# A change to a kernel

A Trainium2 kernel in raw Bass. Each change is traced through the code before it is run; then its result is given, and at the end why.

## The inputs

From the reference program:

~~~python
D_MODEL = 1024
BATCH = 1
SEQ = 256
DEPTH = 2
GRID_W = 64
HEAD_DIM = 64
N_HEADS_TOTAL = D_MODEL // HEAD_DIM
GROUP_HEADS = N_HEADS_TOTAL // 4
GROUP_KV_HEADS = GROUP_HEADS // 2
GQA_GROUP = GROUP_HEADS // GROUP_KV_HEADS
MIX_WIDTH = 4 * GROUP_HEADS * HEAD_DIM
ROPE_THETA = 10000.0
NORM_EPS = 1e-6
Q_BLOCK = 128
NEG_INF = -1e30
NA_WIN_ROWS = 8
NA_WIN_COLS = 16
MLA_Q_RANK = D_MODEL // 4
MLA_KV_RANK = D_MODEL // 8
MLA_NOPE = HEAD_DIM
MLA_ROPE = HEAD_DIM // 2
MLA_V = HEAD_DIM
SW_WINDOW = 128
D_FF = 2816
CONV_W = 3
SPLIT_SIZES = (
    GROUP_HEADS * HEAD_DIM, GROUP_HEADS * HEAD_DIM, GROUP_HEADS * HEAD_DIM,
    MLA_Q_RANK, MLA_KV_RANK, MLA_ROPE,
    GROUP_HEADS * HEAD_DIM, GROUP_KV_HEADS * HEAD_DIM, GROUP_KV_HEADS * HEAD_DIM,
    GROUP_HEADS * HEAD_DIM, GROUP_KV_HEADS * HEAD_DIM, GROUP_KV_HEADS * HEAD_DIM,
)
IN_COLS = sum(SPLIT_SIZES)
HEAD_DIM_2 = D_MODEL // 16
SB_HEADS = 6
ML_HEADS = 6
SG_GROUPS = 4
IN_WIDTH = sum(IN_SIZES)
def setup_inputs(seed=0):
    out = dict(first_inputs(seed))
    for name, value in second_inputs(seed + 1).items():
        if name != "x":
            out[name + "_2"] = value
    return out
def setup_inputs(seed=0):
    import zlib
    import numpy as np
    out = dict(_drawn_inputs(seed))
    spreads = {}
    factors = {'mla_q_gain': 2.866,
     'ax_q_gain': 3.139,
     'ax_k_gain': 3.065,
     'sw_sink': 8.0,
     'conv_b': 4.167,
     'norm1_g_2': 4.338,
     'sb_qn_g_2': 8.0,
     'sb_kn_g_2': 8.0,
     'ml_conv_b_2': 8.0,
     'ml_i_b_2': 64.0,
     'sg_vn_g_2': 8.0,
     'sg_b_2': 8.0,
     'out_g_2': 5.346,
     'norm2_g_2': 8.0}
    for name, (base, spread) in spreads.items():
        noise = np.random.default_rng([zlib.crc32(name.encode()), seed]).standard_normal(out[name].shape)
        drawn = base * np.exp(spread * noise) if base else spread * noise
        out[name] = jnp.asarray(drawn.astype(out[name].dtype))
    for name, factor in factors.items():
        out[name] = (out[name] * factor).astype(out[name].dtype)
    return out
~~~

## The kernel

This version passes the check below. Parts that the changes do not touch are left out, as marked.

~~~python
from collections import namedtuple
from contextlib import ExitStack
import numpy as np
import concourse.bass as bass
from concourse import mybir
F32 = mybir.dt.float32
F32R = mybir.dt.float32r
BF16 = mybir.dt.bfloat16
U32 = mybir.dt.uint32
ALU = mybir.AluOpType
ACT = mybir.ActivationFunctionType
AX = mybir.AxisListType.X
# ... lines 13 to 15 left out
D = 1024
KD = D // P
L = 2
HD = 64
# ... lines 20 to 31 left out
NH6 = 6
# ... lines 33 to 47 left out
CONST2, NCONST2 = plan_of([("strict_big", P), ("causal_big", P), ("pick", NH6 * P)])
def build(nc, a, out, dbg=None, blocks=(1, 2)):
    with ExitStack() as ctx:
        sb = lambda name, shape, dt=F32: ctx.enter_context(nc.sbuf_tensor(name, shape, dt))
        X = sb("X", [P, NT, D])
        CON = sb("CON", [P, NCONST])
        ZERO = sb("ZERO", [P, 512], BF16)
        STAT = sb("STAT", [P, 192])
# ... lines 56 to 62 left out
        bank = [ctx.enter_context(nc.psum_tensor(f"bank{i}", [P, 512], F32)) for i in range(8)]
# ... lines 64 to 69 left out
        def S(name):
            if name not in semaphores:
                semaphores[name] = nc.alloc_semaphore(name, row_loaded[-1].num + 1 + len(semaphores))
                numbers_used.add(semaphores[name].num)
            return semaphores[name]
# ... lines 75 to 78 left out
        def view(ap, *dims, off=0):
            return bass.AP(ap.tensor, ap.offset + off, [list(ap.ap[0])] + [list(d) for d in dims])
# ... lines 81 to 109 left out
        def pool_rstd(pool, ss, scale, n):
            nc.gpsimd.tensor_scalar(ss, ss, scale, EPS, ALU.mult, ALU.add)
            pool.drain()
            shape = [c for _, c in list(ss.ap)[1:]]
            h = view(HALF[:, 0:n], *([(shape[1], shape[0]), (1, shape[1])] if len(shape) == 2 else [(1, n)]))
            return nc.gpsimd.tensor_tensor(ss, ss, h, ALU.pow)
        UNITS, UNIT_N = 8, 2 * 512
        def rope(dve, x1, x2, y1, y2, cos, sin, t1, t2):
            tt = nc.vector.tensor_tensor
            dve.drain()
            tt(t1, x1, cos, ALU.mult)
            tt(t2, x2, sin, ALU.mult)
            dve.drain()
            tt(y1, t1, t2, ALU.subtract)
            dve.drain()
            tt(t1, x2, cos, ALU.mult)
            tt(t2, x1, sin, ALU.mult)
            dve.drain()
            return tt(y2, t1, t2, ALU.add)
# ... lines 129 to 133 left out
        def post_norm(turn, done, out_bank, gain, gain_sem, mg, junk):
            tag = "post"
            before, before_x = 2 * NT * turn, NT * turn
            ss, rstd = STAT[:, 112:116], STAT[:, 116:118]
            def act(act):
                act.wait_ge(*done)
                for t in range(NT):
                    for n in range(2):
                        if n == 1:
                            act.wait_ge(S(tag + "_scaled"), before + 2 * t + 1)
                        nc.scalar.activation(junk[:, 2 * t + n, :], out_bank[t][n][:, :], ACT.Square, scale=D ** -0.5,
                                             accum_out=ss[:, 2 * t + n:2 * t + n + 1]).then_inc(S(tag + "_squares"), 1)
            def pool(pool):
                for t in range(NT):
                    pool.wait_ge(S(tag + "_squares"), before + 2 * t + 2)
                    nc.gpsimd.tensor_scalar(rstd[:, t:t + 1], ss[:, 2 * t:2 * t + 1], ss[:, 2 * t + 1:2 * t + 2], EPS,
# ... lines 150 to 175 left out
        def pre_norm(tag, x_ready, l, which, xn, banks_read=None, first=4, turn=0, late=False):
            ss = STAT[:, 120:122]
# ... lines 178 to 180 left out
            def act_squares(act):
                for t in range(NT):
                    if x_ready:
                        act.wait_ge(*x_ready(t))
                    nc.scalar.activation(xn[:, t, :], X[:, t, :], ACT.Square, scale=D ** -0.5,
                                         accum_out=ss[:, t:t + 1]).then_inc(S(tag + "_squares"), 1)
# ... lines 187 to 190 left out
            def pool(pool):
                for t in range(NT):
                    pool.wait_ge(S(tag + "_squares"), before_t + t + 1)
                    nc.gpsimd.tensor_scalar(ss[:, t:t + 1], ss[:, t:t + 1], EPS, None, ALU.add)
                    pool.drain()
                    nc.gpsimd.tensor_tensor(ss[:, t:t + 1], ss[:, t:t + 1], HALF[:, 0:1], ALU.pow
                                            ).then_inc(S(tag + "_rstd"), 1)
            def dve_scale(dve):
                for t in range(NT):
                    dve.wait_ge(S(tag + "_rstd"), before_t + t + 1)
                    nc.vector.tensor_scalar(xn[:, t, :], X[:, t, :], ss[:, t:t + 1], None, ALU.mult
# ... lines 202 to 226 left out
            return stage(act_squares=act_squares, act_high=act_high, pool=pool, dve_scale=dve_scale, dve_low=dve_low,
                         pe=pe, pe_by_columns=pe_by_columns, rstd=ss, rstd_ready=(S(tag + "_rstd"), before_t + NT), low=lambda k: (S(tag + "_lo"), before_k + max(2, k + 1)))
# ... lines 229 to 272 left out
        def gated_ffn(tag, l, at, x_low):
# ... lines 274 to 292 left out
            def load_down(sp, j, s):
                sp.dma_start(arena(down_raw_at + s * 1024, D), a["w_down"][l, bass.ds(j * P, P), :]
# ... lines 295 to 471 left out
        def first_layers():
# ... lines 473 to 491 left out
            mixed_at = take(NT * D)
# ... lines 493 to 501 left out
            xn = shaped(post_gain_at + 2 * D, NT, D)
# ... lines 503 to 505 left out
            mix_post = arena(post_gain_at, D)
            ffn_post = arena(post_gain_at + D, D)
# ... lines 508 to 510 left out
            out_chunks = [(n, 512) for n in range(0, D, 512)]
# ... lines 512 to 527 left out
            def mixing(l):
# ... lines 529 to 598 left out
                def act(act):
# ... lines 600 to 608 left out
                    def lat_squares():
                        act.drain()
                        for t in range(NT):
                            nc.scalar.activation(junk, z[:, t, B_CQ:B_CQ + 256], ACT.Square, accum_out=ssB[:, t:t + 1])
                            act.drain()
                            last = nc.scalar.activation(junk[:, 0:128], z[:, t, B_CKV:B_CKV + 128], ACT.Square,
# ... lines 615 to 662 left out
                    for n in range(UNITS, n_units):
# ... lines 664 to 677 left out
                        if (c, k) == (3, 7):
                            act.drain()
                            nc.scalar.activation(c_in, cqk, ACT.Square).then_inc(s_("ax_squares"), 1)
# ... lines 681 to 698 left out
                def dve(dve):
                    tt = nc.vector.tensor_tensor
# ... lines 701 to 729 left out
                    def axial_sums():
                        dve.wait_ge(s_("ax_squares"), 1)
                        nc.vector.reduce_sum(ssC, view(c_in, (384, NT), (HD, 6), (1, HD)), AX).then_inc(s_("ax_sums"), 1)
                    def axial_scaled():
# ... lines 734 to 736 left out
                        tt(view(sq, (384, NT), (HD, 6), (1, HD)), view(cqk, (IN1, NT), (HD, 6), (1, HD)),
                           view(ssC, (6, NT), (1, 6), (0, HD)), ALU.mult)
                        dve.drain()
                        tt(c_in, sq, view(ax_gain, (0, NT), (1, 384)), ALU.mult)
# ... lines 741 to 745 left out
                    def low_parts(g0, g1):
                        for g in range(g0, g1):
                            n = groups[g][1]
                            dve.wait_ge(s_("qk_hi"), g + 1)
                            tt(qk_lo[0:n, g, :], bank[g % 4][0:n, 0:T], qk_hi[0:n, g, :], ALU.subtract
                               ).then_inc(s_("qk_lo"), 1)
                    def scaled(h):
# ... lines 753 to 765 left out
                        last = nc.vector.tensor_reduce(nmax[:, h, :], s, AX, ALU.max, negate=True)
# ... lines 767 to 941 left out
            def feeding(l):
# ... lines 943 to 954 left out
                def sp(sp):
                    sp.wait_ge(*mixed.all_scores)
                    sp.dma_start(mix_post, a["mix_post_gain"][l:l + 1, :].broadcast_to([P, D])
# ... lines 958 to 961 left out
                    sp.dma_start(ffn_post, a["ffn_post_gain"][l:l + 1, :].broadcast_to([P, D])
# ... lines 963 to 1065 left out
        def second_layers(ring):
            HEADS_AT, WQ_AT, XN_AT, KEYS_AT, GATES_AT, WORK_AT = 16384, 24576, 32768, 34816, 36864, 38688
            SLOTS_AT = ([UNIT_AT + s * 2 * D for s in (0, 1)] + [HEADS_AT + s * 2 * D for s in range(4)]
                        + [RING_AT + s * 2 * D for s in range(4)] + [UNIT_AT + s * 2 * D for s in (2, 3)])
            slot = [arena(at, 2 * D) for at in SLOTS_AT]
# ... lines 1071 to 1073 left out
            heads_at = region(HEADS_AT, *[6 * T] * 4, NT * 384, NT * NH6 * 65, T, 4)
            sb_hi, sb_lo, ml_hi, ml_lo = [view(parts(at, 6 * T), (T, 6), (1, T)) for at in heads_at[0:4]]
            sbv = shaped(heads_at[4], NT, 384)
            vaug = shaped(heads_at[5], NT, NH6, 65)
            m_row, m_rows = ARENA[0:NH6, heads_at[6]:heads_at[6] + T], arena(heads_at[6], T)
# ... lines 1079 to 1085 left out
            xn = shaped(XN_AT, NT, D)
# ... lines 1087 to 1090 left out
            uv = shaped(uv_at, NT, 512)
            ycat_at, og_at, ml0_at, zs1_at, lg1_at, ml1_at = region(WORK_AT, D, NT * 384, 768, 1024, 1024, 1024)
            ycat = arena(ycat_at, D)
            og = shaped(og_at, NT, 384)
            sbg = arena(zs1_at, 768)
            def row(i):
                return m_row if i == 5 else ARENA[0:NH6, row_at + i * T:row_at + (i + 1) * T]
            acol = view(STAT[:, 64:76], (6, NT), (1, 6))
            ecol = view(STAT[:, 80:92], (6, NT), (1, 6))
            in_to = [("rows", z[:, :, 0:384]), ("rows", z[:, :, 384:768]), ("turned", 0),
                     ("rows", z[:, :, ML_IF:ML_IF + 268]), ("rows", og), ("turned", 2),
# ... lines 1102 to 1107 left out
            def load_params(sp, l):
                one = lambda name, n: a[name][l:l + 1, :].broadcast_to([P, n])
                sp.dma_start(ifb[0:NH6, :], a["ml_if_b"][l, :, :]).then_inc(S("mix2_params"), 16)
# ... lines 1111 to 1116 left out
            def mixing_in(l, ring):
# ... lines 1118 to 1125 left out
                uvv = view(uv[:, 0:1, 256:257], (512, NT), (HD, 4), (1, HD))
                uvf = uv[:, :, 256:512]
# ... lines 1128 to 1149 left out
                def act_take(act, c):
# ... lines 1151 to 1154 left out
                    if c == n_chunks - 1:
                        act.wait_ge(S("vaug_ones"), 1)
                        nc.scalar.mul(d0[:, 0], view(out_bank(c, 0)[:, 0:1], (HD, NH6), (1, HD)), rstd[:, 0:1]
# ... lines 1158 to 1176 left out
                def dve_take_last(dve):
# ... lines 1178 to 1180 left out
                    nc.vector.tensor_scalar(in_chunks[c][3][:, 1], view(out_bank(c, 1)[:, 0:1], (HD, NH6), (1, HD)),
# ... lines 1182 to 1195 left out
                def act(act, attend):
                    for n in range(UNITS, n_units):
# ... lines 1198 to 1203 left out
                        if (c, k) == (3, 2):
                            act.drain()
                            nc.scalar.activation(sqf, z[:, :, 0:768], ACT.Square, scale=HD ** -0.5
                                                 ).then_inc(S("sb_squares"), 1)
# ... lines 1208 to 1216 left out
                        if (c, k) == (8, 3):
                            act.drain()
                            nc.scalar.activation(uv, z[:, :, SG_UV:SG_UV + 512], ACT.Gelu_apprx_tanh)
                            act.drain()
                            nc.scalar.activation(vsq_f, uvf, ACT.Square).then_inc(S("sgv_squares"), 1)
                        if (c, k) == (8, 6):
                            nc.scalar.activation(og, og, ACT.Sigmoid)
# ... lines 1224 to 1242 left out
                def dve(dve, attend):
                    tt, stt = nc.vector.tensor_tensor, nc.vector.scalar_tensor_tensor
# ... lines 1245 to 1256 left out
                    for n in range(UNITS, n_units):
# ... lines 1258 to 1279 left out
                        if (c, k) == (4, 0):
                            dve.wait_ge(S("sb_squares"), 1)
                            nc.vector.reduce_sum(ss12, sq12, AX).then_inc(S("sb_sums"), 1)
                        if (c, k) == (4, 6):
                            dve.wait_ge(S("if_turned"), 1)
                            nc.vector.tensor_scalar(row(0), bank[7][0:NH6, 0:T], ifb[0:NH6, 0:1], None, ALU.add)
                            nc.vector.tensor_scalar(row(1), bank[7][0:NH6, T:2 * T], ifb[0:NH6, 1:2], None, ALU.add
                                                    ).then_inc(S("f_ready"), 1)
                        if (c, k) == (4, 7):
                            dve.wait_ge(S("sb_rstd"), 1)
                            tt(sq12, sbqk, view(ss12, (12, NT), (1, 12), (0, HD)), ALU.mult)
                        if (c, k) == (5, 0):
                            dve.drain()
                            tt(sqf, sqf, view(sbg, (0, NT), (1, 768)), ALU.mult).then_inc(S("sb_ready"), 1)
# ... lines 1294 to 1299 left out
                        if (c, k) == (6, 6):
                            dve.drain()
                            tt(row(0), row(0), row(4), ALU.subtract)
# ... lines 1303 to 1306 left out
                        if (c, k) == (8, 5):
                            dve.drain()
                            tt(row(6), row(4), row(5), ALU.add).then_inc(S("m_ready"), 1)
                        for g in sb_lows.get((c, k), ()):
                            sb_low(dve, g)
                        if (c, k) == (8, 6):
                            dve.wait_ge(S("sgv_squares"), 1)
                            nc.vector.reduce_sum(ss4, vsq, AX).then_inc(S("sgv_sums"), 1)
# ... lines 1315 to 1330 left out
                        if (c, k) == (9, 6):
                            dve.wait_ge(S("ml_sigmoid"), 1)
                            tt(qkm, qkm, sgm, ALU.mult).then_inc(S("ml_silu"), 1)
# ... lines 1334 to 1338 left out
                    tt(ml_lo, qkm, ml_hi, ALU.subtract).then_inc(S("ml_low"), 1)
# ... lines 1340 to 1357 left out
                def pe(pe, attend):
                    def turn_if():
                        pe.wait_ge(S("in2_taken_act"), 4)
                        for side in range(2):
                            for t in range(NT):
                                last = nc.tensor.transpose(bank[7][0:NH6, side * T + t * P:side * T + (t + 1) * P],
                                                           z[:, t, ML_IF + side * NH6:ML_IF + (side + 1) * NH6], ident)
# ... lines 1365 to 1372 left out
                    def turn_cols():
                        pe.wait_ge(S("em_ready"), 1)
                        id6 = ident[0:NH6, 0:NH6]
# ... lines 1376 to 1433 left out
            groups_until = [2, 5]
# ... lines 1435 to 1437 left out
            SB_OUT, ML_OUT, SG_OUT = bank[2], bank[3], bank[0]
            y_bank = (bank[2], bank[3])
            q_bank, key_bank = bank[6], bank[7]
            zs = [arena(XN_AT + j * 384, 384) for j in range(2)] + [arena(at, 512) for at in (zs1_at, zs1_at + 512, HT_AT + 2 * D)]
            lg = [arena(XN_AT + 768 + j * 384, 384) for j in range(2)] + [arena(at, 512) for at in (lg1_at, lg1_at + 512, HT_AT + 2 * D + 512)]
            mlw = [arena(ml0_at + j * 384, 384) for j in range(2)] + [arena(at, 512) for at in (ml1_at, ml1_at + 512, HT_AT + 2 * D + 1024)]
            yT = [shaped(HT_AT + t * 2 * D, KD, P) for t in range(NT)]
# ... lines 1445 to 1448 left out
            coef, root_junk = STAT[:, 160:166], STAT[:, 166:167]
            xss, x_rstd = STAT[:, 108:112], STAT[:, 112:114]
            HT = [shaped(HT_AT + t * 2 * D, KD, P) for t in range(NT)]
            wq_at = [WQ_AT + h % 4 * 2 * D for h in range(PH)]
            wq_at[4:6] = [UNIT_AT + s * 2 * D for s in (2, 3)]
            gain_row = arena(HT_AT + D, D)
# ... lines 1455 to 1470 left out
            choices = [choice(XN_AT + D, HT_AT + 7 * 512), choice(WORK_AT, WORK_AT + 1008)]
# ... lines 1472 to 1482 left out
            def mixing_out(l, ring, next_loads):
# ... lines 1484 to 1510 left out
                def of_heads(ap, n, step=HD):
                    return view(ap, (step, n), (1, HD))
# ... lines 1513 to 1629 left out
                def gates(pe):
# ... lines 1631 to 1633 left out
                    for t in range(NT):
                        for g in range(SGG):
                            last = mm(SG_OUT[:, (t * SGG + g) * HD:(t * SGG + g + 1) * HD], sgw[:, g, :],
                                      uv[:, t, 256 + g * HD:256 + (g + 1) * HD], start=True, stop=True)
                    last.then_inc(S("sg_gate"), 1)
                def gated(dve):
                    dve.wait_ge(S("sg_gate"), 1)
                    for g in range(SGG):
                        u = uv[:, :, g * HD:(g + 1) * HD]
# ... lines 1643 to 1653 left out
                def load_wq(sp, h):
                    sp.dma_start(shaped(wq_at[h], 2, D),
# ... lines 1656 to 1659 left out
                def sp(sp):
# ... lines 1661 to 1666 left out
                    sp.dma_start(gain_row, a["norm2_g_2"][l:l + 1, :].broadcast_to([P, D])
# ... lines 1668 to 1681 left out
                def pool(pool):
# ... lines 1683 to 1687 left out
                    for i, (t, c) in enumerate(rows):
                        if i == 2:
                            pool.wait_ge(S("sb_values"), N_GROUPS)
                            pool.wait_ge(S("ml_values"), N_GROUPS)
# ... lines 1692 to 1712 left out
                def pe(pe):
# ... lines 1714 to 1723 left out
                    def ml_values(j):
# ... lines 1725 to 1727 left out
                        values(ML_OUT, 65, j, mlw[j], lambda kb, h: vaug[:, kb, h, :]).then_inc(S("ml_values"), 1)
                    def sb_values(j):
# ... lines 1730 to 1735 left out
                        values(SB_OUT, HD, j, lg[j], lambda kb, h: sbv[:, kb, h * HD:(h + 1) * HD]
                               ).then_inc(S("sb_values"), 1)
                    def turn_y(t):
                        pe.wait_ge(S("y_scaled"), t + 1)
                        for k in range(KD):
                            last = nc.tensor.transpose(y_bank[k // 4][:, k % 4 * P:(k % 4 + 1) * P],
                                                       ycat[:, k * P:(k + 1) * P], ident)
# ... lines 1743 to 1765 left out
                    def queries(s):
# ... lines 1767 to 1774 left out
                        for side in range(2):
                            w = shaped(wq_at[h] + side * D, KD, P)
                            for k in range(KD):
                                if len(ts) == NT:
                                    to, x = q_bank[:, side * T:(side + 1) * T], view(HT[0][:, k, :], (2 * D, NT), (1, P))
                                    to = view(to, (P, NT), (1, P))
                                else:
                                    at = side * T + ts[0] * P
                                    to, x = q_bank[:, at:at + P], HT[ts[0]][:, k, :]
                                last = mm(to, w[:, k, :], x, start=(k == 0), stop=(k == KD - 1), skip_group_check=True)
                        last.then_inc(S("q_filled"), 1)
                    def key_scores(s):
                        h, ts = steps[s]
                        pe.wait_ge(S("keys_loaded"), 16)
                        pe.wait_ge(S("q_taken"), s + 1)
                        if s >= 1:
                            pe.wait_ge(S("sc_taken"), s)
                        for side in range(2):
                            for t in ts:
                                last = mm(key_bank[:, (2 * side + t) * P:(2 * side + t + 1) * P], q_ring[s % 2][:, side, t, :],
                                          keysT[:, h, side, :], start=True, stop=True, skip_group_check=True)
                        last.then_inc(S("sc_filled"), 1)
                    def add_row(i):
                        t, c = rows[i]
                        pe.wait_ge(S("diagonals_waiting"), 1)
                        nc.tensor.sem_inc(S("diagonals_waiting"), -1)
                        for n in range(2):
                            last = mm(row_banks[t][n][:, :], diag[i % N_DIAG],
                                      slot[slot_of[i]][:, D + n * 512:D + (n + 1) * 512],
                                      start=(c == 0), stop=(c == NPICK - 1), skip_group_check=True)
                        last.then_inc(S("row_used"), 1)
                    sb_scores(pe, 2)
                    sb_values(0)
                    sb_values(1)
                    ml_values(0)
                    ml_values(1)
                    ml_rows(pe, 2)
                    ml_rows(pe, 3)
                    turn_y(0)
                    suffix_sums(pe, 2)
                    suffix_sums(pe, 3)
                    out(0, 0)
                    out(0, 1)
                    ml_scores(pe, 2)
                    turn_x(0)
                    sb_scores(pe, 4)
                    queries(0)
                    ml_rows(pe, 4)
                    key_scores(0)
                    suffix_sums(pe, 4)
                    ml_values(2)
                    sb_values(2)
                    sb_values(3)
                    ml_scores(pe, 4)
                    ml_values(3)
                    ml_values(4)
                    sb_values(4)
                    queries(1)
                    key_scores(1)
                    turn_y(1)
                    out(1, 0)
                    out(1, 1)
                    def rows_in_a_loop(i0, count):
                        with nc.tensor.Fori(0, count):
                            for i in range(i0, i0 + SLOTS):
                                add_row(i)
                    looped = [(132, 10)]
                    inside = [i for i0, count in looped for i in range(i0, i0 + count * SLOTS)]
                    for i in range(len(rows)):
                        for i0, count in looped:
                            if i == i0:
                                rows_in_a_loop(i0, count)
                        if i in inside:
                            continue
                        add_row(i)
                        if i in step_after_row:
                            queries(step_after_row[i])
                        if i - 4 in step_after_row:
                            key_scores(step_after_row[i - 4])
                        if i == TURN_ROW:
# ... lines 1855 to 1869 stand in the diff
                    def root_ahead():
                        nc.scalar.activation(root_junk, HALF[:, 2:3], ACT.Sqrt, scale=-1.0)
                    def take_y(t):
                        act.wait_ge(S("y_turned"), 2 * t + 1)
                        for k in range(4):
                            last = nc.scalar.mul(yT[t][:, k, :], y_bank[0][:, k * P:(k + 1) * P], gain(k))
                        last.then_inc(S("yT_act"), 1)
                    def x_squares(t):
                        for c in range(2):
                            act.wait_ge(S("x_added"), 2 * t + c + 1)
                            cols = slice(c * 512, (c + 1) * 512)
                            nc.scalar.activation(xn[:, t, cols], X[:, t, cols], ACT.Square, scale=D ** -0.5,
                                                 accum_out=xss[:, 2 * t + c:2 * t + c + 1]).then_inc(S("x_squares"), 1)
                    def take_x(t):
                        act.wait_ge(S("x_turned"), 2 * t + 1)
                        for k in range(4):
                            last = nc.scalar.mul(HT[t][:, k, :], out_banks[t][0][:, k * P:(k + 1) * P], x_gain(k))
                        last.then_inc(S("ht_act"), 1)
                    def take_queries(s):
                        ts = steps[s][1]
                        act.wait_ge(S("q_filled"), s + 1)
                        if s >= 2:
                            act.wait_ge(S("sc_filled"), s - 1)
                        t0, n = ts[0], len(ts)
                        nc.scalar.copy(q_ring[s % 2][:, :, t0:t0 + n, :], view(q_bank[:, t0 * P:t0 * P + 1], (T, 2), (P, n), (1, P))
                                       ).then_inc(S("q_taken"), 1)
                    def take_scores(s):
                        h, ts = steps[s]
                        act.wait_ge(S("sc_filled"), s + 1)
                        act.wait_ge(S("x_rstd"), ts[-1] + 1)
                        for t in ts:
                            last = nc.scalar.mul(sc[h][:, :, t, :], view(key_bank[:, t * P:t * P + 1], (T, 2), (1, P)),
                                                 x_rstd[:, t:t + 1])
                        last.then_inc(S("sc_taken"), 1)
                    def gate_exp(u):
                        t, h = units[u]
                        g = gate[:, t, h * TOPK:(h + 1) * TOPK]
                        act.wait_ge(S("gate_arg"), u + 1)
                        nc.scalar.activation(g, g, ACT.Exp, accum_out=gate_sum[:, u:u + 1]).then_inc(S("gate_exp"), 1)
                    def gelu(i):
                        t, c = rows[i]
                        act.wait_ge(S("dots_ready"), i + 1)
                        nc.scalar.activation(gelu_dots[:, t, c:c + 1], dots[:, t, c:c + 1], ACT.Gelu_apprx_tanh
                                             ).then_inc(S("gelu_ready"), 1)
                    root_ahead()
                    y_squares(0)
                    y_root(0)
                    magnitudes(act, 2, 3)
                    logs(act, 2, 3)
                    take_y(0)
                    ml_weight(act, 2)
                    ml_weight(act, 3)
                    sb_weight(act, 2)
                    sb_weight(act, 3)
                    x_squares(0)
                    take_x(0)
                    magnitudes(act, 4)
                    logs(act, 4)
                    take_queries(0)
                    take_scores(0)
                    ml_weight(act, 4)
                    sb_weight(act, 4)
                    root_ahead()
                    y_squares(1)
# ... lines 1934 to 1941 stand in the diff
                        if i == ADD_ROW:
                            x_squares(1)
                        if i == TAKE_ROW:
                            take_x(1)
                        if i - 4 in step_after_row:
                            take_queries(step_after_row[i - 4])
                        if i - 7 in step_after_row:
                            take_scores(step_after_row[i - 7])
                        u = i // TOPK + 1
                        if i % TOPK == 1 and AHEAD <= u < len(units):
                            gate_exp(u)
                def dve(dve):
                    v = nc.vector
                    tt, stt = v.tensor_tensor, v.scalar_tensor_tensor
                    def ml_probs(j):
                        dve.wait_ge(S("ml_weight"), j + 1)
                        dve.wait_ge(S("ml_scores"), j + 1)
                        stt(mlw[j], used(ml_bank[j], j), HD ** -0.5, mlw[j], ALU.mult, ALU.mult).then_inc(S("ml_probs"), 1)
# ... lines 1960 to 1972 stand in the diff
                        tt(ss[:, 6:12], ss[:, 6:12], d, ALU.mult)
                        dve.drain()
# ... lines 1975 to 1990 stand in the diff
                            last = v.tensor_scalar(yT[t][:, k, :], y_bank[1][:, (k - 4) * P:(k - 3) * P], gain(k), None, ALU.mult)
                        last.then_inc(S("yT_dve"), 1)
                    def add_mixed(t):
                        for c in range(2):
                            dve.wait_ge(S("out2_done"), 2 * t + c + 1)
                            xx = X[:, t, c * 512:(c + 1) * 512]
                            tt(xx, xx, out_banks[t][c][:, :], ALU.add).then_inc(S("x_added"), 1)
                    def x_sum(t):
                        dve.wait_ge(S("x_squares"), 2 * t + 2)
                        v.tensor_scalar(xss[:, 2 * t:2 * t + 1], xss[:, 2 * t:2 * t + 1], xss[:, 2 * t + 1:2 * t + 2], EPS,
                                        ALU.add, ALU.add).then_inc(S("x_sums"), 1)
                    def normed(t):
                        dve.wait_ge(S("x_rstd"), t + 1)
                        if t == 0:
                            dve.wait_ge(S("x_gain_loaded"), 16)
                        stt(xn[:, t, :], X[:, t, :], x_rstd[:, t:t + 1], gain_row, ALU.mult, ALU.mult
                            ).then_inc(S("x_xn"), 1)
                    def take_x(t):
                        dve.wait_ge(S("x_turned"), 2 * t + 2)
                        tt(HT[t][:, 4:8, :], view(out_banks[t][1][:, :], (P, 4), (1, P)),
                           view(x_gain(4), (1, 4), (0, P)), ALU.mult).then_inc(S("ht_dve"), 1)
                    def first_choice(u):
                        t, h = units[u]
                        w = choices[u >= AHEAD]
                        dve.wait_ge(S("sc_taken"), step_of[t, h] + 1)
                        for side in range(2):
                            v.max(w.sv[:, side, 0:8], sc[h][:, side, t, :])
                        dve.drain()
                        for side in range(2):
                            v.max_index(w.siu[:, side, 0:8], w.sv[:, side, 0:8], sc[h][:, side, t, :])
                            v.match_replace(w.rest[:, side, :], w.sv[:, side, 0:8], sc[h][:, side, t, :], -3e38)
                        dve.drain()
                        for side in range(2):
                            v.max(w.sv[:, side, 8:16], w.rest[:, side, :])
                        dve.drain()
                        for side in range(2):
                            v.max_index(w.siu[:, side, 8:16], w.sv[:, side, 8:16], w.rest[:, side, :])
                        v.tensor_tensor(view(w.best, (16, 16), (1, 16)), view(w.sv[:, 0, 0:1], (1, 16), (0, 16)),
                                        view(w.sv[:, 1, 0:1], (0, 16), (1, 16)), ALU.add)
                        dve.drain()
                    def best_eight(u):
                        w = choices[u >= AHEAD]
                        v.max(w.bv[:, 0:8], w.best)
                        v.tensor_copy(view(w.si, (1, 2 * TOPK)), view(w.siu, (1, 2 * TOPK)))
                        dve.drain()
                        v.max_index(w.bpu[:, 0:8], w.bv[:, 0:8], w.best)
                    def next_eight(u):
                        t, h = units[u]
                        w = choices[u >= AHEAD]
                        v.match_replace(w.rest2, w.bv[:, 0:8], w.best, -3e38)
                        dve.drain()
                        v.max(w.bv[:, 8:16], w.rest2)
                        dve.drain()
                        v.max_index(w.bpu[:, 8:16], w.bv[:, 8:16], w.rest2)
                        v.tensor_scalar(gate[:, t, h * TOPK:(h + 1) * TOPK], w.bv, w.bv[:, 0:1], None, ALU.subtract
                                        ).then_inc(S("gate_arg"), 1)
                        dve.drain()
                    def second_choice(u):
                        best_eight(u)
                        next_eight(u)
                    def numbers(u, c0=0, n=TOPK):
                        t, h = units[u]
                        w = choices[u >= AHEAD]
                        ku, kf, idx = [view(x[:, 0, c0:c0 + 1], (TOPK, 2), (1, n)) for x in (w.ku, w.kf, w.idx)]
                        bpu, number = w.bpu[:, c0:c0 + n], w.number[:, c0:c0 + n]
                        eq = view(w.eq[:, 0, 0:1, 0:1], (n * TOPK, 2), (TOPK, n), (1, TOPK))
                        dve.drain()
                        v.tensor_scalar(ku[:, 0, :], bpu, 4, None, ALU.logical_shift_right)
                        v.tensor_scalar(ku[:, 1, :], bpu, 15, None, ALU.bitwise_and)
                        dve.drain()
                        v.tensor_copy(kf, ku)
                        dve.drain()
                        v.tensor_tensor(eq, view(w.kf[:, 0, c0:c0 + 1], (TOPK, 2), (1, n), (0, TOPK)),
                                        const("iota", (0, 2), (0, n), (1, TOPK)), ALU.is_equal)
                        dve.drain()
                        v.tensor_tensor(eq, eq, view(w.si, (TOPK, 2), (0, n), (1, TOPK)), ALU.mult)
                        dve.drain()
                        v.reduce_sum(idx, eq, AX)
                        dve.drain()
                        v.scalar_tensor_tensor(number, idx[:, 0, :], float(NKEY), idx[:, 1, :], ALU.mult, ALU.add)
# ... lines 2071 to 2082 left out
                    def row_dots(i):
                        t, c = rows[i]
                        u = slot[slot_of[i]][:, 0:D]
# ... lines 2086 to 2107 left out
                    y_scaled(0)
                    softplus(dve, 2)
                    softplus(dve, 3)
                    take_y(0)
# ... lines 2112 to 2127 left out
                    y_scaled(1)
                    take_y(1)
# ... lines 2130 to 2219 left out
def constants():
# ... lines 2221 to 2236 left out
    before = p[:, None] < p
# ... lines 2238 to 2248 left out
    pick = np.zeros((P, NH6, P))
    for h in range(NH6):
# ... lines 2251 to 2253 left out
def lay_out(i):
# ... lines 2255 to 2265 left out
    r["w_out"] = np.ascontiguousarray(f["w_out"].reshape(L, 4, 256, D)[:, [3, 1, 2, 0]]).reshape(L, D, D)
# ... lines 2267 to 2283 left out
    r["sb_gain"] = np.concatenate([np.tile(f["sb_qn_g_2"], (1, NH6)), np.tile(f["sb_kn_g_2"], (1, NH6))], axis=1)
# ... lines 2285 to 2293 left out
    r["uv_rows"] = np.concatenate([f["peer_u_2"], f["peer_v_2"]], axis=2).reshape(L * NKEY * NKEY, 2 * D)
# ... lines 2295 to 2297 left out
def kernel(**inputs):
# ... lines 2299 to 2305 left out
    out = nc.dram_tensor("out_x", (1, T, D), F32, kind="ExternalOutput").ap()
# ... lines 2307 to 2309 left out
~~~

## The check

Each version is built for the chip and then run in the instruction-level simulator with its race detector on. The run must end, and the outputs must be finite and agree with the reference within bounds. A version can fail by a data race, a semaphore race, a deadlock, NaN or inf, wrong values, a read of memory that it has not written, or a refusal by the build. The simulator fills memory that was never written with NaN and refuses most reads of bytes that still belong to an earlier tile.

## Change 1, to the kernel above

~~~diff
--- before.py
+++ after.py
@@ -1855,15 +1855,24 @@
                             turn_x(1)
                 def act(act):
                     def y_squares(t):
-                        act.wait_ge(S("ml_values"), groups_until[t])
+                        def sb_squares():
+                            act.wait_ge(S("sb_values"), groups_until[t])
+                            nc.scalar.activation(ycat[:, 0:384], SB_OUT[:, 0:384], ACT.Square).then_inc(S("y_squares"), 1)
+                        def ml_squares():
+                            act.wait_ge(S("ml_values"), groups_until[t])
+                            nc.scalar.activation(of_heads(ycat[:, 384:768], NH6), of_heads(ML_OUT[:, 0:390], NH6, 65),
+                                                 ACT.Square).then_inc(S("y_squares"), 1)
                         if t == 1:
                             act.wait_ge(S("y_turned"), 2)
                         else:
                             act.wait_ge(S("sg_out"), 1)
-                        nc.scalar.activation(ycat[:, 768:D], uv[:, t, 0:256], ACT.Square)
-                        nc.scalar.activation(of_heads(ycat[:, 384:768], NH6), of_heads(ML_OUT[:, 0:390], NH6, 65), ACT.Square)
-                        act.wait_ge(S("sb_values"), groups_until[t])
-                        nc.scalar.activation(ycat[:, 0:384], SB_OUT[:, 0:384], ACT.Square).then_inc(S("y_squares"), 1)
+                        nc.scalar.activation(ycat[:, 768:D], uv[:, t, 0:256], ACT.Square).then_inc(S("y_squares"), 1)
+                        if t == 0:
+                            sb_squares()
+                            ml_squares()
+                        else:
+                            ml_squares()
+                            sb_squares()
                     def y_root(t):
                         act.wait_ge(S("y_sums"), t + 1)
                         nc.scalar.activation(ss16[t], ss16[t], ACT.Sqrt).then_inc(S("y_root"), 1)
@@ -1934,8 +1943,8 @@
                     y_root(1)
                     take_queries(1)
                     take_scores(1)
+                    take_y(1)
                     gate_exp(0)
-                    take_y(1)
                     gate_exp(1)
                     for i in range(len(rows)):
                         gelu(i)
@@ -1960,13 +1969,20 @@
                     def y_sums(t):
                         ss, d = ss16[t], den[t]
                         sums = view(ML_OUT[:, 64:65], (65, NH6))
-                        dve.wait_ge(S("y_squares"), t + 1)
-                        v.reduce_sum(ss, view(ycat, (HD, 16), (1, HD)), AX)
+                        def summed(i0, n, squares):
+                            dve.wait_ge(S("y_squares"), 3 * t + squares)
+                            v.reduce_sum(ss[:, i0:i0 + n], view(ycat[:, i0 * HD:i0 * HD + 1], (HD, n), (1, HD)), AX)
+                        summed(12, 4, 1)
+                        if t == 0:
+                            summed(0, 6, 2)
+                        summed(6, 6, 3 if t == 0 else 2)
                         stt(d, sums, -1.0, ecol[:, t, :], ALU.mult, ALU.max)
                         dve.drain()
                         tt(d, d, sums, ALU.max)
                         dve.drain()
                         v.reciprocal(d, d)
+                        if t == 1:
+                            summed(0, 6, 3)
                         dve.drain()
                         tt(ss[:, 6:12], ss[:, 6:12], d, ALU.mult)
                         dve.drain()
@@ -1975,16 +1991,17 @@
                         v.tensor_scalar(ss, ss, 1.0 / HD, EPS, ALU.mult, ALU.add).then_inc(S("y_sums"), 1)
                     def y_scaled(t):
                         each = lambda ap, n: view(ap, (1, n), (0, HD))
+                        og_t = of_heads(og[:, t, :], NH6)
+                        tt(og_t, og_t, of_heads(ML_OUT[:, 0:390], NH6, 65), ALU.mult)
                         dve.wait_ge(S("y_root"), t + 1)
                         v.reciprocal(ss16[t], ss16[t])
                         dve.drain()
                         tt(coef, ss16[t][:, 6:12], den[t], ALU.mult)
                         tt(of_heads(ycat[:, 0:384], NH6), of_heads(SB_OUT[:, 0:384], NH6), each(ss16[t][:, 0:6], NH6), ALU.mult)
-                        dve.drain()
-                        tt(of_heads(ycat[:, 384:768], NH6), of_heads(ML_OUT[:, 0:390], NH6, 65), each(coef, NH6), ALU.mult)
                         tt(of_heads(ycat[:, 768:D], SGG), of_heads(uv[:, t, 0:256], SGG), each(ss16[t][:, 12:16], SGG), ALU.mult)
                         dve.drain()
-                        tt(ycat[:, 384:768], ycat[:, 384:768], og[:, t, :], ALU.mult).then_inc(S("y_scaled"), 1)
+                        tt(of_heads(ycat[:, 384:768], NH6), of_heads(og[:, t, :], NH6), each(coef, NH6), ALU.mult
+                           ).then_inc(S("y_scaled"), 1)
                     def take_y(t):
                         dve.wait_ge(S("y_turned"), 2 * t + 2)
                         for k in range(4, KD):
~~~

### Trace

1. The hunks, in order.
 - `y_squares`: the wait on `ml_values` moves below the `uv` square. There are now three increments of `y_squares` per `t` instead of one. Order is uv, SB, ML for t=0 and uv, ML, SB for t=1. It touches `ycat`, bank 2 (`SB_OUT`) and bank 3 (`ML_OUT`).
 - ACT main list: `take_y(1)` moves ahead of `gate_exp(0)`.
 - `y_sums`: one 16-head reduction becomes three slices of `ss`, with waits `3 * t + squares`.
 - `y_scaled`: `og` is multiplied in place by `ML_OUT` before the `y_root` wait. One drain and one pass over `ycat[:, 384:768]` go, and the last product takes `og` times `coef`.

2. Counts of `y_squares`. For t=0 ACT raises it to 1 (uv), 2 (SB), 3 (ML). DVE calls `summed(12, 4, 1)` at 1, `summed(0, 6, 2)` at 2 and `summed(6, 6, 3)` at 3. Heads 12..15 are columns 768..1023, heads 0..5 are 0..383, heads 6..11 are 384..767, matching the squares in that order. For t=1 ACT raises it to 4 (uv), 5 (ML), 6 (SB). DVE waits 4 for heads 12..15, then `summed(6, 6, 2)` at 5, then `summed(0, 6, 3)` at 6. Every wait meets its own producer. All increments come from ACT, whose queue the Trainium skill (PSUM page) gives as strict FIFO, with increments attached to the engine instruction firing on completion. The printed lines hold no other waiter on this semaphore; parts of `pe` and `pool` are left out.

3. Can ACT overwrite `ycat` too early now that the `ml_values` wait comes later? For t=1 the first write still follows `act.wait_ge(S("y_turned"), 2)`. The consumers `take_y` wait `2t+1` and `2t+2`, so 2 covers both halves of `turn_y(0)`, the transposes that read `ycat`. For t=0 the write of `ycat[:, 768:D]` still follows `sg_out`, which the removed order also required. Some uses of the `WORK_AT` words before this stage are in lines left out; `region` gives `ycat` its own words beside `og`, `ml0`, `zs1`, `lg1` and `ml1`, so neither score weights nor PE operands of `ml_values` lie in it. No conflict follows from the printed lines.

4. Do two engines meet in one PSUM bank? Formerly DVE waited for every square before touching PSUM. At t=0 ACT reads bank 2 after `sb_values` 2 while PE may be writing `ml_values(0)` and `ml_values(1)` to bank 3: separate banks. DVE reads `sums` of bank 3 only in `stt`, after `summed(6, 6, 3)` waited 3, so ACT's ML square has completed. At t=1 PE runs `ml_values(2)`, `sb_values(2)`, `sb_values(3)`, `ml_values(3)`, `ml_values(4)`, `sb_values(4)`. ACT waits `ml_values` 5, reads bank 3 while PE may write bank 2, then waits `sb_values` 5 before reading bank 2. DVE reads bank 3 after count 5, while ACT may be in bank 2. Each overlap is between distinct banks.

5. Is the early product `tt(og_t, og_t, of_heads(ML_OUT[:, 0:390], NH6, 65), ALU.mult)` safe? It runs before the `y_root` wait. `y_sums` needs to have run first on DVE: its call for each t comes ahead of that of `y_scaled`, and both are DVE code. So DVE has already seen count 3 (or 6). That covers PE's final `ml_values` through ACT, ACT's read of bank 3, and ACT's earlier `og` sigmoid, which is ahead on the FIFO. The next PE write to bank 3 is `turn_y`, gated by `y_scaled`. That increment sits on the last `tt`, with two `dve.drain()` calls after the `ML_OUT` read. One PSUM input and one SBUF input is legal, and `[P,6,64]` shapes agree.

6. Read-after-write on DVE in `y_scaled`. The VectorE page warns that the pipeline flush does not make a same-engine read-after-write safe, so explicit drains matter. `og` is written, `dve.drain()` follows the reciprocal, and a second drain stands before `og` is read. `coef` is written after the first drain and read after the second. The SB and uv products write disjoint `ycat` columns and read `ss16`, written before the first drain. The removed drain only separated `coef` from its first user, which is now below the remaining one.

7. Same question in `y_sums`. The slices of `ss` are written before at least one drain for both t. For t=1 `summed(0, 6, 3)` stands between `v.reciprocal(d, d)` and a drain. The next instructions read `ss[:, 6:12]` and `d`, both drained; the unchanged second multiplication and final `tensor_scalar` follow with drains. `d` itself depends on `sums` and `ecol`, not on `ss`. ACT's `y_root` waits `y_sums`, whose increment is on the final op, so partial sums are not seen.

8. Do values change? Before: (ML × coef) × og; now: (og × ML) × coef. `og` is a sigmoid, so the product does not grow. `og[:, t, :]` is used once per t, and t=0 and t=1 own different 384 columns, so the in-place write does not disturb the other block. The printed code has no later reader of raw `og`.

9. Does moving `take_y(1)` close a cycle? ACT waits `y_turned` 3, so PE must reach `turn_y(1)`, behind `key_scores(1)`. That needs `q_taken` 2 from `take_queries(1)` and `sc_taken` 1 from `take_scores(0)`, both earlier on ACT. `turn_y(1)` waits `y_scaled` 2, so DVE must pass `y_scaled(1)`, which needs `y_root(1)`, also earlier on ACT. A wait on `gate_exp` by DVE before `y_scaled(1)` would close a cycle. DVE lines just before it are left out, but the printed unit functions `first_choice` through `next_eight` and `numbers` contain no such wait. PE's printed list up to `turn_y(1)` has none either.

10. Weighing: no counting, bank or drain fault appears. The riskiest new access is the early DVE read of `ML_OUT` with the in-place `og` write; it is closed by the wait in `summed` for the ML square and by the gating of `turn_y` on `y_scaled`. The remaining doubt is the moved `take_y(1)` against unprinted DVE lines. The forecast is a pass.

Verdict before the run: it passes the check (chance of passing: 83 in 100).

### Result

The version passed the check. It also gave the right result on a Trainium2 chip.

## Why change 1 passed

A near version failed with a data race:

~~~text
PsumBankConflict: PSUM bank conflict (core 0): Activation READ(bank3) and the earlier DVE READ(bank3) both use PSUM bank 3, partitions 0-31, and nothing orders them: the earlier instruction is DVE instruction #1162 and engine Activation is only synchronized with DVE instructions through #1159.
[cut]
~~~

From that version to this one:

~~~diff
--- before.py
+++ after.py
@@ -1976,5 +1976,5 @@
                         if t == 0:
                             summed(0, 6, 2)
-                        dve.wait_ge(S("ml_values"), groups_until[t])
+                        summed(6, 6, 3 if t == 0 else 2)
                         stt(d, sums, -1.0, ecol[:, t, :], ALU.mult, ALU.max)
                         dve.drain()
@@ -1982,10 +1982,5 @@
                         dve.drain()
                         v.reciprocal(d, d)
-                        og_t = og[:, t, :]
-                        tt(of_heads(og_t, NH6), of_heads(og_t, NH6), of_heads(ML_OUT[:, 0:390], NH6, 65), ALU.mult)
-                        if t == 0:
-                            summed(6, 6, 3)
-                        else:
-                            summed(6, 6, 2)
+                        if t == 1:
                             summed(0, 6, 3)
                         dve.drain()
@@ -1997,4 +1992,6 @@
                     def y_scaled(t):
                         each = lambda ap, n: view(ap, (1, n), (0, HD))
+                        og_t = of_heads(og[:, t, :], NH6)
+                        tt(og_t, og_t, of_heads(ML_OUT[:, 0:390], NH6, 65), ALU.mult)
                         dve.wait_ge(S("y_root"), t + 1)
                         v.reciprocal(ss16[t], ss16[t])
~~~

The place most likely to break is bank 3 (`ML_OUT`), which ACT and DVE both read. ACT reads it in `ml_squares`; DVE reads it in `stt(d, sums, ...)`, in `tt(d, d, sums, ALU.max)`, and in the new `og_t` product.

The line that keeps this right is `summed(6, 6, 3 if t == 0 else 2)`, ahead of `stt`. It waits `y_squares` at 3 for t=0 and 5 for t=1, and those counts are the increments on ACT's `ml_squares` itself. The `og_t` product comes later on the DVE queue, so the same wait covers it.

The near version had `dve.wait_ge(S("ml_values"), groups_until[t])` there. That orders DVE after PE but not after ACT, which waits on the same `ml_values`. Both engines could then read bank 3 together. The message reports that: Activation READ(bank3) against DVE READ(bank3), with Activation synchronized only through DVE #1159 while the read is #1162. It does not name the source lines; the DVE read is likely `stt`, `tt(d, d, sums, ALU.max)` or the near version's early `og` product.

The rule is in the message and in the Trainium skill's PSUM page: two engines on one bank and quadrant collide, reads against reads included. The passing version also ran correctly on a chip; no chip run of the near version is shown.

The trace in hindsight. The forecast was right. Step 4 decided it: it asks whether two engines meet in one bank and finds that DVE reads `sums` only after the ML square's count, 3 at t=0 and 5 at t=1. Step 5 extends this to the early `og` product.

One detail of step 4 is false: DVE reads `sums` not only in `stt` but also in `tt(d, d, sums, ALU.max)`. That read comes later on the DVE queue, so the same wait covers it and the conclusion stands. 

The result settles the doubt of steps 9 and 10, that `take_y(1)` ahead of `gate_exp(0)` might close a cycle through DVE lines left out. Step 3 on earlier uses of the `WORK_AT` words, and step 5's "The next PE write to bank 3 is `turn_y`", also rest partly on lines not printed, such as `ml_rows`. The pass shows no fault there.

To carry over. When a change splits one wait so that a second engine may read PSUM earlier, check that its new wait counts the other reader's completion and not only the matmul's, or that the other reader waits for it, since two engines reading one bank and quadrant also conflict.
